# A change to a kernel

A Trainium2 kernel in raw Bass. Each change is traced through the code before it is run; then its result is given, and at the end why.

## The inputs

From the reference program:

~~~python
D_MODEL = 1024
BATCH = 1
SEQ = 512
DEPTH = 2
CTX_LEN = 256
GRID_W = 64
HEAD_DIM = 64
GLA_HEADS = 4
GLA_DK = 32
GLA_DV = 64
GLA_RANK = 16
GLA_TAU = 16.0
GLA_CHUNK = 64
NAT_HEADS = 4
NAT_WIN_ROWS = 8
NAT_WIN_COLS = 16
SWA_Q_HEADS = 8
SWA_KV_HEADS = 2
SWA_WINDOW = 128
SWA_BLOCK = SWA_WINDOW
ROPE_BASE = 10000.0
N_EXPERTS = 16
EXPERT_FF = 1024
CAPACITY_FACTOR = 2
NORM_EPS = 1e-6
GLA_WIDTH = GLA_HEADS * GLA_DV
NAT_WIDTH = NAT_HEADS * HEAD_DIM
SWA_WIDTH = SWA_Q_HEADS * HEAD_DIM
MIX_WIDTH = GLA_WIDTH + NAT_WIDTH + SWA_WIDTH
KV_WIDTHS = (GLA_HEADS * GLA_DK, GLA_WIDTH, GLA_RANK, GLA_RANK, NAT_WIDTH, NAT_WIDTH, SWA_KV_HEADS * HEAD_DIM, SWA_KV_HEADS * HEAD_DIM)
Q_WIDTHS = (GLA_HEADS * GLA_DK, GLA_WIDTH, NAT_WIDTH, SWA_WIDTH)
KV_WIDTH = sum(KV_WIDTHS)
IN_WIDTH = KV_WIDTH + sum(Q_WIDTHS)
kernel_name = 'hybrid_dit_gla_natten_swa_ecmoe'
_drawn_inputs = setup_inputs
def setup_inputs(seed: int = 0) -> dict:
    key = jax.random.key(seed)
    ks = jax.random.split(key, 18)
    def nrm(k, shape, scale):
        return jax.random.normal(k, shape, jnp.float32) * scale
    return {
        'x': nrm(ks[0], (BATCH, SEQ, D_MODEL), 1.0),
        'c': nrm(ks[1], (BATCH, D_MODEL), 1.0),
        'ctx': nrm(ks[2], (BATCH, CTX_LEN, D_MODEL), 1.0),
        'c_ctx': nrm(ks[3], (D_MODEL,), 1.0),
        'w_mod': nrm(ks[4], (DEPTH, D_MODEL, 6 * D_MODEL), 0.5 * D_MODEL ** -0.5),
        'b_mod': nrm(ks[5], (DEPTH, 6 * D_MODEL), 0.02),
        'norm_gains': 1.0 + nrm(ks[6], (DEPTH, 4, D_MODEL), 0.05),
        'w_in': nrm(ks[7], (DEPTH, D_MODEL, IN_WIDTH), D_MODEL ** -0.5),
        'w_out': nrm(ks[8], (DEPTH, MIX_WIDTH, D_MODEL), MIX_WIDTH ** -0.5),
        'gla_a_up': nrm(ks[9], (DEPTH, 2, GLA_RANK, GLA_HEADS * GLA_DK), GLA_RANK ** -0.5),
        'gla_a_bias': 1.0 + nrm(ks[10], (DEPTH, 2, GLA_HEADS * GLA_DK), 0.5),
        'gla_norm': 1.0 + nrm(ks[11], (DEPTH, GLA_DV), 0.05),
        'nat_rpb': nrm(ks[12], (DEPTH, NAT_HEADS, 2 * NAT_WIN_ROWS - 1, 2 * NAT_WIN_COLS - 1), 0.02),
        'swa_sink': nrm(ks[13], (DEPTH, SWA_Q_HEADS), 0.5),
        'w_router': nrm(ks[14], (DEPTH, D_MODEL, N_EXPERTS), D_MODEL ** -0.5),
        'w_gate': nrm(ks[15], (DEPTH, N_EXPERTS, D_MODEL, EXPERT_FF), D_MODEL ** -0.5),
        'w_up': nrm(ks[16], (DEPTH, N_EXPERTS, D_MODEL, EXPERT_FF), D_MODEL ** -0.5),
        'w_down': nrm(ks[17], (DEPTH, N_EXPERTS, EXPERT_FF, D_MODEL), EXPERT_FF ** -0.5),
    }
def setup_inputs(seed=0):
    import zlib
    import numpy as np
    out = dict(_drawn_inputs(seed))
    spreads = {}
    factors = {'nat_rpb': 8.0, 'swa_sink': 8.0}
    for name, (base, spread) in spreads.items():
        noise = np.random.default_rng([zlib.crc32(name.encode()), seed]).standard_normal(out[name].shape)
        drawn = base * np.exp(spread * noise) if base else spread * noise
        out[name] = __import__('jax').numpy.asarray(drawn.astype(out[name].dtype))
    for name, factor in factors.items():
        out[name] = (out[name] * factor).astype(out[name].dtype)
    return out
~~~

## The kernel

This version passes the check below. Parts that the changes do not touch are left out, as marked.

~~~python
import concourse.bass as bass
from concourse import mybir
from contextlib import ExitStack
P = 128
D = 1024
KC = D // P
LAT, CTX = 512, 256
TOK = LAT + CTX
NLT, NCT = LAT // P, CTX // P
NT = NLT + NCT
DEPTH = 2
GRID_W = 64
# ... lines 13 to 70 left out
GK, GQ, NQ, NK, SK, SQ, AL = 0, 1, 2, 4, 6, 7, 11
# ... lines 72 to 74 left out
C_ID, C_MF, C_MB, C_COS, C_SIN, C_ROT, C_HM, C_SUM = 0, 128, 256, 384, 896, 1408, 1536, 1540
# ... lines 76 to 79 left out
PER = {"z": 2, "z_out": 2, "softplus": 2, "scan": 12, "totc": 2, "ke_arg": 2, "ke_exp": 2, "ke": 2,
       "tot_exp": 1, "keT": 3, "keT_out": 1, "dSm": 10, "dS": 5, "state": 10, "rope": 5, "rot": 5,
       "q_arg": 6, "q_exp": 6, "qk": 6, "gla_ms": 1, "gla_rms": 1, "gate_silu": 1, "gate_gain": 1 + NT,
       "gla_o": 1, "router_in": 1, "router_parts": 2, "router_sb": 2,
       "logits": 1, "logit_sub": 1, "logit_exp": 1, "aff": 1, "affT": 1, "picked": 1, "vals": 1, "pickedT": 2, "ptok": 1, "comb": 1 + NLT, "acc": NCT + 1,
       "proj": 2 * NT + 29, "proj_out": 2 * NT + 29, "scores": NT, "masked": NT, "A": NT, "o": NT, "o_out": NT,
# ... lines 86 to 100 left out
def before(name, l, half):
    return sum(PASSES[name][:2 * l + (half == "f")])
def bass_hybrid_dit(nc, x_all, cvec, consts, band_d, iotarow_d, params_d, nat_bias, wstream, xkeep, xn_lat, xn_ctx, acc_lat, acc_ctx, out):
# ... lines 104 to 108 left out
    V, S, T = nc.vector, nc.scalar, nc.tensor
    ctx = ExitStack()
    with ctx:
        def sb(name, n, dt=f32):
            return ctx.enter_context(nc.sbuf_tensor(name, [P, n], dt))
# ... lines 114 to 126 left out
        ps = ctx.enter_context(nc.psum_tensor("ps", [P, 8 * 512], f32))
        def bank(b, n=512, at=0):
            return ps[:, b * 512 + at:b * 512 + at + n]
        def v3(ap, a):
            return ap.rearrange("p (a b) -> p a b", a=a)
        ident = cst[:, C_ID:C_ID + P]
        X = v3(big[:, 0:NT * D], NT)
        GROW = v3(big[:, NT * D:NT * D + 2 * D], 2)
        XN = v3(big[:, 8 * D:8 * D + NT * D], NT)
        FM = v3(big[:, 0:NFM * TOK], NFM)
# ... lines 137 to 139 left out
        ACC = v3(hT[:, :], NT)
# ... lines 141 to 145 left out
        rs = small[:, 16:16 + 12]
# ... lines 147 to 158 left out
        KW = 5 * P
        BIAS = [w(3 * NAT_KEYS * i, 3 * NAT_KEYS) for i in range(2)]
        PR = [w(1536 + KW * i, KW) for i in range(6)]
        PTP = [v3(w(1536 + 6 * KW + 2 * KW * i, 2 * KW), 2) for i in range(2)]
# ... lines 163 to 182 left out
        PT_L, PT_C = [take(512) for _ in range(2)], [take(256) for _ in range(2)]
# ... lines 184 to 191 left out
        YL = [take(512) for _ in range(2)]
# ... lines 193 to 196 left out
        SQUARES, GAIN_X = w(tokens_at, D), w(tokens_at + D, D)
        GROW_F = [w(picked_at + D, D), w(picked_at, D)]
# ... lines 199 to 214 left out
        X_CTX = v3(hT[:, 0:NCT * D], NCT)
        NORM = [big[:, NT * D + t * P:NT * D + (t + 1) * P] for t in range(NLT)] + [hT[:, (NCT * KC + c) * P:(NCT * KC + c + 1) * P] for c in range(NCT)]
        sems = {}
        def sem(name):
            if name not in sems:
                sems[name] = ctx.enter_context(nc.semaphore(name))
            return sems[name]
# ... lines 222 to 252 left out
        def tiles(l):
            return [4, 5, 0, 1, 2, 3] if l < DEPTH - 1 else [0, 1, 2, 3]
# ... lines 255 to 288 left out
        def in_layer(l, p):
            return 0 <= p < pairs(l)
        def is_lat(l, p):
            return in_layer(l, p) and kind_of(l, p)[3] > 0
        def is_mid(l, p):
            return in_layer(l, p) and kind_of(l, p)[3] == 3 * P
        def lat_upto(l, p):
            return sum(is_lat(k, q) for k in range(l + 1) for q in range(pairs(k) if k < l else p + 1))
        def mid_upto(l, p):
            return sum(is_mid(k, q) for k in range(l + 1) for q in range(pairs(k) if k < l else p + 1))
        def head_scores(p, nl):
            s0 = 1536 * (p % 2)
            if not nl:
                return ps[:, s0:s0 + 1024].rearrange("p (j c) -> p j c", j=2)[:, :, 0:CTX]
            a = s0 + 384 - nl
            return ps[:, a:a + 2 * (512 + nl)].rearrange("p (j c) -> p j c", j=2)[:, :, 0:nl + CTX]
# ... lines 305 to 310 left out
        T4, T5, PV, RT = bank(6), v3(bank(7, 256), 2), bank(7, P, 256), bank(7, P, 384)
        def stats(p):
            at_ = 8960 + 16 * (p % 4)
            return {n: w(at_ + 2 * i, 2) for i, n in enumerate(("max", "neg", "sum", "sink", "den", "recip"))}
        STEPS = NT - 1
        F_ORD, B_ORD = [4, 5, 0, 1, 2, 3], [5, 4, 3, 2, 1, 0]
        ZERO_DMAS = 16 * NT
        C_ZERO, ONES_SET = 1, 2
        SUMMED = [NLT, NLT + 1, 1]
# ... lines 320 to 325 stand in the diff
            return 32 * i + 32 * PAIRS * l
        def mod_steps(l, units_done):
            return (2 * KC * units_done) if l == 0 else 2 * KC * len(MOD_DVE[0]) + KC * units_done
        def mod_vectors(l, r):
# ... lines 330 to 337 left out
        def _(sp):
# ... lines 339 to 341 left out
            def used(n):
# ... lines 343 to 345 left out
                elif kind == "m":
                    sp.wait_ge(sem("modrow"), mod_place(k))
                elif kind == "out":
                    sp.wait_ge(sem("wo"), len(tiles(l)) + l * PER["wo"])
# ... lines 350 to 353 left out
            for t in range(NT):
                sp.dma_start(X[:, t, :], x_all[t * P:(t + 1) * P, :]).then_inc(sem(f"x_in{t}"), 16)
# ... lines 356 to 361 left out
            for l in range(DEPTH):
                for j in range(SLOTS):
                    if j < RING:
                        used(last_in(l, turned(l, j)))
                    elif j == SLOTS - 2:
# ... lines 367 to 399 left out
            for t in range(NLT):
                sp.wait_ge(sem("x_ready"), t + 1 + (DEPTH - 1) * NLT)
                sp.dma_start(out[t * P:(t + 1) * P, :], X[:, t, :]).then_inc(sem("stored"), 16)
            sp.wait_ge(sem("stored"), 16 * NLT)
        @block.gpsimd
        def _(pool):
# ... lines 406 to 416 left out
            for l in range(DEPTH):
                us = units(l)
                if l:
                    for t in range(NLT):
                        pool.wait_ge(sem("x_ready"), t + 1)
                        pool.dma_start(xkeep[t * P:(t + 1) * P, :], X[:, t, :]).then_inc(sem("x_saved"), 16)
# ... lines 423 to 443 left out
                pool.memset(BAND[:, 3 * P:3 * P + CTX], 0.0).then_inc(sem("pool_set"), 1)
# ... lines 445 to 453 left out
                for q in range(pairs(l)):
                    pool.wait_ge(sem("recip"), q + 1 + l * PER["recip"])
                    if q >= 2:
                        pool.wait_ge(sem("pv"), q - 1 + l * PER["pv"])
# ... lines 458 to 467 left out
                pool.wait_ge(sem("pv"), pairs(l) + l * PER["pv"])
                for t in tiles(l):
                    src = x_all if l == 0 else xkeep
                    pool.dma_start(X[:, t, :], src[t * P:(t + 1) * P, :]).then_inc(sem(f"x_rows{t}"), 16)
                for i, t in enumerate(tiles(l)):
                    pool.wait_ge(sem("x_mid"), i + 1 + l * PER["x_mid"])
                    pool.wait_ge(sem("xn"), i + 1 + before("xn", l, "f"))
                    pool.dma_start(xkeep[t * P:(t + 1) * P, :], X[:, t, :]).then_inc(sem("x_saved"), 16)
# ... lines 476 to 491 left out
                pool.wait_ge(sem("xn_saved"), 16 * (len(tiles(l)) + l * NT))
# ... lines 493 to 495 left out
                def scatter_add(n):
                    pool.wait_ge(sem("yev"), n + 1)
                    pool.wait_ge(sem("added"), ZERO_DMAS + 32 * n)
                    pool.indirect_dma_start(acc_lat, bass.IndirectOffsetOnAxis(ap=add_l[:, n:n + 1], axis=0), YL[n % 2], None,
                                            compute_op=ALU.add).then_inc(sem("added"), 16)
                    pool.indirect_dma_start(acc_ctx, bass.IndirectOffsetOnAxis(ap=add_c[:, n:n + 1], axis=0), YC[n % 2][:, 0:D // 4], None,
                                            compute_op=ALU.add).then_inc(sem("added"), 16)
                def x_again():
# ... lines 504 to 509 left out
                    for t in range(NLT):
                        pool.dma_start(X[:, t, :], xkeep[t * P:(t + 1) * P, :]).then_inc(sem(f"x_rows{t}"), 16)
                if ctx_too:
# ... lines 513 to 526 left out
                    for t in tiles(l):
                        if t < NLT:
                            src = acc_lat[2 * P * t:2 * P * (t + 1), :].rearrange("(p h) c -> p (h c)", h=2)
                        else:
                            src = acc_ctx[4 * P * (t - NLT):4 * P * (t - NLT + 1), :].rearrange("(p h) c -> p (h c)", h=4)
                        pool.dma_start(XN[:, t, :], src).then_inc(sem(f"x_rows{t}"), 16)
# ... lines 533 to 540 left out
        def _(act):
# ... lines 542 to 548 left out
            def norm_square(l, half, i, t):
                if l and half == "a":
                    if t < NLT:
                        act.wait_ge(sem("x_ready"), t + 1 + (l - 1) * NLT)
# ... lines 553 to 557 left out
            def norm_scale(l, half, i, t):
                act.wait_ge(sem("rms"), i + 1 + before("rms", l, half))
                S.activation(XN[:, t, :], X[:, t, :], ACT.Copy, scale=rs[:, NT + t:NT + t + 1]).then_inc(sem("xn"), 1)
            def x_ctx():
                for k in range(KC):
                    act.wait_ge(sem("xT"), 2 * k + 2)
                    S.activation(hTv[:, k, LAT:TOK], bank(2 * (k % 2) + 1, CTX), ACT.Copy).then_inc(sem("h_ctx"), 1)
# ... lines 565 to 570 left out
            def project_out(l, unit, parts):
                n = n_items(l, unit)
                for dst, b, k, shape in parts:
                    act.wait_ge(sem("proj"), n + 1 + l * PER["proj"])
                    query = NQ <= b < NK or SQ <= b < AL
                    S.activation(dst, shape(bank(n % 4, k)), ACT.Copy, scale=SCALE if query else 1.0).then_inc(sem("proj_out"), 1)
# ... lines 577 to 600 left out
            def gla_keys(l):
                act.wait_ge(sem("keT"), 3 + l * PER["keT"])
                S.activation(w(GX, 12 * P), ps[:, 4 * 512:4 * 512 + 12 * P], ACT.Copy).then_inc(sem("keT_out"), 1)
# ... lines 604 to 611 left out
            def gla_rms(l):
                n = width(l) // P
                for i, t in enumerate(tiles(l)):
# ... lines 615 to 621 left out
            def modrow(g, row, src):
# ... lines 623 to 627 left out
                S.activation(row, src, ACT.Copy).then_inc(sem("modrow_out"), 1)
            def attend(l):
                def exponential(q, j):
                    t, kind, h, nl = kind_of(l, q)
                    st = stats(q)
                    act.wait_ge(sem("max"), q + 1 + l * PER["max"])
# ... lines 634 to 639 stand in the diff
                        act.wait_ge(sem("pv"), q - 1 + l * PER["pv"])
                    S.activation(PTP[q % 2][:, 1, 0:512], T4, ACT.Copy).then_inc(sem("pt1"), 1)
                for p in range(pairs(l) + 2):
                    if in_layer(l, p - 1):
# ... lines 644 to 649 stand in the diff
                            st = stats(p - 1)
                            S.activation(st["sink"], st["sink"], ACT.Exp).then_inc(sem("den"), 1)
                    if l == 0 and p == ATT_AT[-1]:
                        modrow(ATT_GROUP, MODROW, bank(2))
                    if p == pairs(l):
                        nt = width(l) // P
                        act.wait_ge(sem("glaT"), l + 1)
                        S.activation(hTv[:, 0:2, 0:nt * P], v3(ps[:, 0:2 * TOK], 2)[:, :, 0:nt * P], ACT.Copy).then_inc(sem("glaT_out"), 1)
            def gate_rows(l, half):
                n = 2 if l < DEPTH - 1 else 1
                act.wait_ge(sem("grow"), n + before("grow", l, half))
                S.activation(big[:, NT * D:NT * D + n * D], ps[:, 4 * 512:4 * 512 + n * D], ACT.Copy).then_inc(sem("grow_out"), 1)
            def post_att(l):
                ts = tiles(l)
                n = len(ts)
                turned = before("xT", l, "f") + (4 if l < DEPTH - 1 else 0)
                def h_part(k, wch, dst, src):
                    return S.activation(dst, src, ACT.Identity, scale=colv[:, 1, wch, 0, k:k + 1], bias=colv[:, 1, wch, 1, k:k + 1])
                act.wait_ge(sem("cols"), 2 * (2 * l + 1) + 2)
                for i, t in enumerate(ts):
                    act.wait_ge(sem("wo"), i + 1 + l * PER["wo"])
                    square(ps[:, (i % 2) * D:(i % 2) * D + D], SQUARES, ss[:, t:t + 1], "psq")
                    if i == 2 and l < DEPTH - 1:
                        for k in range(KC // 2):
                            act.wait_ge(sem("xT"), k // 2 + 1 + before("xT", l, "f"))
                            last = h_part(k, 1, hTv[:, k, LAT:TOK], bank(4 + k // 2, CTX, k % 2 * CTX))
# ... lines 676 to 686 left out
            def h_next(ks, third):
                at_, wch, b0 = ((LAT, 1, 4), (0, 0, 4), (2 * P, 0, 0))[third]
                for k in ks:
                    last = S.activation(hTv[:, k, at_:at_ + 2 * P], bank(b0, 2 * P, k * 2 * P), ACT.Identity,
                                        scale=colv[:, 0, wch, 0, k:k + 1], bias=colv[:, 0, wch, 1, k:k + 1])
# ... lines 692 to 699 stand in the diff
                else:
                    act.wait_ge(sem("comb"), 2 + t)
                    src = ps[:, (t % 2) * D:(t % 2) * D + D]
                square(src, SQUARES, ss[:, t:t + 1], "psq")
            def next_square(l, t):
                if t < NLT:
                    act.wait_ge(sem("x_ready"), t + 1 + l * NLT)
                    src = X[:, t, :]
                else:
                    act.wait_ge(sem("xc_ready"), t - NLT + 1)
                    src = X_CTX[:, t - NLT, :]
                square(src, SQUARES, ss[:, NT + t:NT + t + 1], "sq")
# ... lines 712 to 726 left out
            def post_last(l):
                S.activation(AFM[:, 15:16], ones[:, 0:1], ACT.Sqrt)
                for t in tiles(l):
                    output_square(l, t)
            def ffn(l):
                ctx_too = l < DEPTH - 1
                nt = len(tiles(l))
                act.wait_ge(sem("router_parts"), 1 + l * PER["router_parts"])
                if ctx_too:
                    S.activation(RPART[:, LAT:TOK], bank(7, CTX), ACT.Copy)
                S.activation(RPART[:, 0:3 * P], bank(6, 3 * P), ACT.Copy).then_inc(sem("router_sb"), 1)
                act.wait_ge(sem("router_parts"), 2 + l * PER["router_parts"])
                S.activation(RPART[:, 3 * P:LAT], bank(4, P), ACT.Copy).then_inc(sem("router_sb"), 1)
# ... lines 740 to 742 left out
                last = S.activation(GROW_F[0], ps[:, 2 * 512:4 * 512], ACT.Copy)
# ... lines 744 to 757 left out
                def outputs(i, e):
                    n = 2 * i + e
                    act.wait_ge(ffn_used[5], n + 1)
                    S.activation(YL[e], bank(6), ACT.Copy, scale=VALT[:, n:n + 1]).then_inc(sem("yev"), 1)
# ... lines 762 to 774 left out
                def expert(i, e, last_pair):
# ... lines 776 to 786 left out
                    else:
                        act.wait_ge(*unit_used(l, i * 2 + e, 5))
                        S.activation(YL[e][0:64, :], bank(3)[0:64, :], ACT.Copy)
                        S.activation(YL[1 - e][64:P, :], bank(3)[64:P, :], ACT.Copy).then_inc(sem("yev"), 1)
# ... lines 791 to 807 left out
            for l in range(DEPTH):
# ... lines 809 to 819 left out
                for t in range(NT):
                    act.wait_ge(sem("proj"), n + 1 + l * PER["proj"])
                    m = 256 if t < NLT else 512
                    S.activation(TM[:, t, TM_GV:TM_GV + m], bank(n % 4, m), ACT.Copy).then_inc(sem("proj_out"), 1)
                    n += 1
                for j in range(3):
                    act.wait_ge(sem("proj"), n + 1 + l * PER["proj"])
                    if j < 2:
                        S.activation(TM[:, 2 * j:2 * j + 2, TM_NV:TM_SV], v3(bank(n % 4), 2), ACT.Copy).then_inc(sem("proj_out"), 1)
                    else:
                        S.activation(NV_LAST, bank(n % 4, 2 * P), ACT.Copy).then_inc(sem("proj_out"), 1)
# ... lines 831 to 835 left out
                S.activation(router[:, :, 0:NE], v3(ringv[:, lap(ru)[0], KC * 384:KC * 400], KC), ACT.Copy).then_inc(sem("router_in"), 1)
                gg = width(l) // P
                for t in range(NT):
                    act.wait_ge(sem("proj"), n + 1 + l * PER["proj"])
                    m = 384 if t < gg else P
                    S.activation(TM[:, t, TM_SV:TM_SV + m], bank(n % 4, m), ACT.Copy).then_inc(sem("proj_out"), 1)
# ... lines 842 to 858 left out
        def _(dve):
            link = Chain(dve, "dve_chain")
# ... lines 861 to 867 left out
            def rms(l, half, i, t):
                dve.wait_ge(sem("sq"), i + 1 + before("sq", l, half))
                V.reciprocal(rs[:, NT + t:NT + t + 1], ss[:, NT + t:NT + t + 1]).then_inc(sem("rms"), 1)
            def mod_out(g, src):
# ... lines 872 to 876 left out
                V.tensor_tensor(v3(modc[:, l * 96 + a:l * 96 + a + n], n // 2), v3(src[:, 8 * n0:8 * n1], n // 2),
                                prm[:, b0:b0 + n // 2].unsqueeze(2).broadcast_to([P, n // 2, 2]), ALU.add).then_inc(sem("mod_out"), 1)
# ... lines 879 to 890 left out
            def h_lat():
                dve.wait_ge(sem("h_t"), KC)
                for k in range(KC):
                    V.tensor_scalar(hTv[:, k, 0:LAT], hTv[:, k, 0:LAT], colv[:, 0, 0, 0, k:k + 1], colv[:, 0, 0, 1, k:k + 1],
                                    ALU.mult, ALU.add).then_inc(sem("h_t"), 1)
# ... lines 896 to 918 left out
            def gla_decay(l):
# ... lines 920 to 924 left out
                for d in range(2):
                    V.tensor_scalar(E[d][:, LAT:TOK], bank(6, CTX, CTX * d), bias[d], None, ALU.add).then_inc(sem("z_out"), 1)
# ... lines 927 to 945 left out
            def gla_state(l):
# ... lines 947 to 957 left out
                def step(i):
# ... lines 959 to 964 left out
                    for d, order in enumerate((F_ORD, B_ORD)):
                        a, b = order[i], order[i + 1]
                        V.scalar_tensor_tensor(STATE[d][:, b, :], STATE[d][:, a, :], grs[:, 6 * d + a:6 * d + a + 1],
                                               bank(4 + i % 2, 256, 256 * d), ALU.mult, ALU.add).then_inc(sem("state"), 1)
# ... lines 969 to 974 left out
            def rope(l, i):
# ... lines 976 to 979 left out
                V.tensor_tensor(FM[:, b, 0:LAT], FM[:, b, 0:LAT], ROT, ALU.add).then_inc(sem("rope"), 1)
# ... lines 981 to 993 left out
            def gla_queries(l):
# ... lines 995 to 997 left out
                for d in range(2):
                    for i in range(3):
                        dve.wait_ge(sem("q_exp"), 3 * d + i + 1 + l * PER["q_exp"])
                        src = FM[:, GK, 0:n] if i == 1 else q
                        V.scalar_tensor_tensor(E[3 * d + i][:, 0:n], E[3 * d + i][:, 0:n], 1.0 if i == 1 else DK ** -0.5,
                                               src, ALU.mult, ALU.mult).then_inc(sem("qk"), 1)
                dve.wait_ge(sem("qk"), 6 + l * PER["qk"])
            def gla_out(l):
                ts = tiles(l)
                def output(i):
                    dve.wait_ge(sem("o"), i + 1 + l * PER["o"])
                    V.tensor_copy(glao[:, ts[i] * 256:(ts[i] + 1) * 256], bank(6 + i % 2, 256)).then_inc(sem("o_out"), 1)
                by_head = v3(ps[:, 0:GLA_H * 512], GLA_H)
                for i in range(len(ts)):
# ... lines 1012 to 1019 left out
                    V.tensor_tensor(A_SB[i % 2], A_SB[i % 2], A_TMP, ALU.add).then_inc(sem("A"), 1)
# ... lines 1021 to 1024 left out
            def attend(l):
# ... lines 1026 to 1028 left out
                def masks(p):
                    t, kind, h, nl = kind_of(l, p)
                    if kind == "n":
                        b = BIAS[h // 2]
                        return [b[:, 0:nl + CTX], b[:, NAT_KEYS:NAT_KEYS + CTX + nl]]
                    if t == 0:
                        return [BAND[:, P:3 * P + CTX], v3(BAND[:, CTX:6 * P + CTX], 2)[:, :, P:3 * P]]
                    if t == NLT - 1:
                        return [v3(BAND[:, 0:6 * P], 2)[:, :, 0:2 * P], BAND[:, 3 * P:5 * P + CTX]]
                    return [BAND[:, 0:3 * P + CTX], BAND[:, 3 * P:6 * P + CTX]]
                def masked_scores(p):
# ... lines 1040 to 1045 left out
                    for j, mask in enumerate(masks(p)):
                        dst, scores = PR[2 * (p % 3) + j][:, 0:nl + CTX], head_scores(p, nl)[:, j, :]
                        if len(mask.shape) == 3:
                            dst, scores = v3(dst, 2), v3(scores, 2)
                        last = V.tensor_tensor_reduce(dst, scores, mask, 1.0, -3.0e38, ALU.add, ALU.max, stats(p)["max"][:, j:j + 1])
                    link(last)
                def maxima(p):
# ... lines 1053 to 1057 left out
                    else:
                        link(V.reduce_max(st["max"], head_scores(p, nl), AX))
                    if kind == "s":
                        link(V.scalar_tensor_tensor(st["neg"], st["max"], -1.0, sinks(nsink[:, l * SWA_H:(l + 1) * SWA_H], h), ALU.mult, ALU.min))
                        p0 = l * PARAMS + P_SINK
                        V.tensor_tensor(st["sink"], sinks(prm[:, p0:p0 + SWA_H], h), st["neg"], ALU.add).then_inc(sem("max"), 1)
                    else:
                        V.tensor_scalar(st["neg"], st["max"], -1.0, None, ALU.mult).then_inc(sem("max"), 1)
                def first_turned(q):
# ... lines 1067 to 1076 stand in the diff
                def reciprocals(q):
                    st = stats(q)
                    dve.wait_ge(sem("exp"), 2 * q + 2 + l * PER["exp"])
                    den = st["sum"]
                    if kind_of(l, q)[1] == "s":
                        done = sum(kind_of(k, r)[1] == "s" for k in range(l + 1) for r in range(pairs(k) if k < l else q + 1))
                        dve.wait_ge(sem("den"), done)
                        link(V.tensor_tensor(st["den"], st["sum"], st["sink"], ALU.add))
                        den = st["den"]
                    V.reciprocal(st["recip"], den).then_inc(sem("recip"), 1)
                def mix(q):
                    t, kind, h, nl = kind_of(l, q)
                    dve.wait_ge(sem("pv"), q + 1 + l * PER["pv"])
                    r = RBC[q % 2]
                    link(V.tensor_copy(r, RT))
                    if kind == "n" and nl:
                        dst = by_column(hTv[:, 2 + h // 2, 0:LAT], False)[:, 16 * t:16 * (t + 1), :]
                        V.tensor_tensor(dst, by_column(PV, True), by_column(r, True), ALU.mult).then_inc(sem("mix"), 1)
                    else:
                        k = 2 + h // 2 if kind == "n" else 4 + h // 2
                        V.tensor_tensor(hTv[:, k, t * P:(t + 1) * P], PV, r, ALU.mult).then_inc(sem("mix"), 1)
# ... lines 1098 to 1104 stand in the diff
                    if in_layer(l, p - 2):
                        reciprocals(p - 2)
                    if p < pairs(l):
                        maxima(p)
# ... lines 1109 to 1123 left out
            def post_att(l):
                ts = tiles(l)
                n = len(ts)
                turned = before("xT", l, "f") + (4 if l < DEPTH - 1 else 0)
                def h_part(k, wch, dst, src):
                    return V.tensor_scalar(dst, src, colv[:, 1, wch, 0, k:k + 1], colv[:, 1, wch, 1, k:k + 1], ALU.mult, ALU.add)
# ... lines 1130 to 1134 left out
                for i, t in enumerate(ts):
# ... lines 1136 to 1141 left out
                    link(V.reciprocal(rs[:, t:t + 1], ss[:, t:t + 1]))
                    V.scalar_tensor_tensor(GAIN_X, ps[:, (i % 2) * D:(i % 2) * D + D], rs[:, t:t + 1], GROW[:, 0 if t < NLT else 1, :],
                                           ALU.mult, ALU.mult).then_inc(sem("y_used"), 1)
                    dve.wait_ge(sem("y_used"), i + 1 + before("y_used", l, "a"))
                    dve.wait_ge(sem(f"x_rows{t}"), X_BACK[l])
                    V.tensor_tensor(X[:, t, :], X[:, t, :], GAIN_X, ALU.add).then_inc(sem("x_mid"), 1)
# ... lines 1148 to 1167 left out
            def post_middle(l):
                def sums_ctx(c):
                    acc = v3(XN[:, NLT + c, :], 4)
                    V.tensor_tensor(acc, acc, v3(ps[:, 0:4 * 512], 4)[:, :, c * CTX:(c + 1) * CTX], ALU.add).then_inc(sem("acc"), 1)
                def new_x(i):
                    t = tiles(l)[i]
                    dve.wait_ge(sem("psq"), i + 1 + before("psq", l, "f"))
                    link(V.reciprocal(rs[:, t:t + 1], ss[:, t:t + 1]))
                    if t < NLT:
                        src = XN[:, t, :] if t in SUMMED else ps[:, (t % 2) * D:(t % 2) * D + D]
                        V.scalar_tensor_tensor(XN[:, t, :], src, rs[:, t:t + 1], GROW_F[0], ALU.mult, ALU.mult)\
                            .then_inc(sem("y_used"), 1)
                        dve.wait_ge(sem("y_used"), t + 1 + before("y_used", l, "f"))
                        dve.wait_ge(sem(f"x_rows{t}"), X_AGAIN[l])
                        V.tensor_tensor(X[:, t, :], X[:, t, :], XN[:, t, :], ALU.add).then_inc(sem("x_ready"), 1)
                    else:
                        link(V.scalar_tensor_tensor(XN[:, t, :], XN[:, t, :], rs[:, t:t + 1], GROW_F[1], ALU.mult, ALU.mult))
                        V.tensor_tensor(X_CTX[:, t - NLT, :], X_CTX[:, t - NLT, :], XN[:, t, :], ALU.add).then_inc(sem("xc_ready"), 1)
                def normal(i):
                    t = tiles(l)[i]
                    dve.wait_ge(sem("sq"), i + 1 + before("sq", l + 1, "a"))
                    link(V.reciprocal(rs[:, NT + t:NT + t + 1], ss[:, NT + t:NT + t + 1]))
                    V.tensor_scalar(NORM[t], ident, rs[:, NT + t:NT + t + 1], None, ALU.mult).then_inc(sem("xn"), 1)
                for t in range(NLT, NT):
                    dve.wait_ge(sem(f"x_rows{t}"), ACC_READ_CTX)
                dve.wait_ge(sem("comb"), 1)
# ... lines 1194 to 1200 left out
                dve.wait_ge(sem("comb"), 3)
                V.tensor_tensor(XN[:, 1, :], XN[:, 1, :], ps[:, D:2 * D], ALU.add).then_inc(sem("acc"), 1)
# ... lines 1203 to 1212 left out
                dve.wait_ge(sem("xT"), 2 + before("xT", l + 1, "a"))
                h_next(range(KC // 2), 1)
                dve.wait_ge(sem("xT"), 3 + before("xT", l + 1, "a"))
# ... lines 1216 to 1237 stand in the diff
                for q in range(4):
                    V.memset(PART[32 * q:32 * q + 32, 0:1], float(q // 2))
                    last = V.memset(PART[32 * q:32 * q + 32, 1:2], float(q))
                link(last)
# ... lines 1242 to 1244 left out
                link(V.reduce_max(st[:, 0:nt], lg, AX))
                V.tensor_tensor(LOG[:, 0:nt, :], lg, st[:, 0:nt].unsqueeze(2).broadcast_to([P, nt, NE]), ALU.subtract)\
                    .then_inc(sem("logit_sub"), 1)
                link(V.memset(AFF, -1.0))
                dve.wait_ge(sem("logit_exp"), 1 + l * PER["logit_exp"])
                link(V.reduce_sum(st[:, 8:8 + nt], LOG[:, 0:nt, :], AX))
                link(V.reciprocal(st[:, 8:8 + nt], st[:, 8:8 + nt]))
# ... lines 1252 to 1260 left out
                link(V.tensor_copy(a[0], ps[0:m, 7 * 512:7 * 512 + 2 * P]))
                for r in range(CAP_L // 8):
                    sl = slice(8 * r, 8 * r + 8)
                    src, dst = a[r % 2], a[(r + 1) % 2]
                    link(V.max(VALS[0:m, sl], src))
                    found = V.max_index(idxu[0:m, sl], VALS[0:m, sl], src)
                    link(V.match_replace(dst, VALS[0:m, sl], src, -1.0) if r + 1 < CAP_L // 8 else found)
                wide = [(0, 2, slice(0, CAP_L)), (32, 2, slice(None, None, -1))] + ([(64, 1, slice(0, CAP_C))] if ctx_too else [])
                for src, dst, done in ((VALS, VALW, "vals"), (idxu, IDXW, "picked")):
                    for r0, n, order in wide:
                        picks = src[r0:r0 + NE, order].rearrange("p (t c) -> p t c", t=n).unsqueeze(2).broadcast_to([NE, n, 4, 32])
# ... lines 1272 to 1276 left out
                link(V.tensor_copy(part, val_t[:, :, 32:32 + NE]))
# ... lines 1278 to 1309 left out
            def ffn(l):
# ... lines 1311 to 1335 left out
                def add(i, begins):
                    for c in range(per):
                        t, half = tiles(l)[c // 2], c % 2
                        dve.wait_ge(sem("comb"), i * per + (c + 1 + l * PER["comb"]))
                        d = ACC[:, t, half * 512:half * 512 + 512]
                        if begins:
                            V.tensor_copy(d, bank(COMB_BANKS[c % 3])).then_inc(sem("acc"), 1)
                        else:
                            V.tensor_tensor(d, d, bank(COMB_BANKS[c % 3]), ALU.add).then_inc(sem("acc"), 1)
# ... lines 1345 to 1367 left out
                def closing(i, e):
                    dve.wait_ge(sem("table_in"), 48)
                    V.tensor_scalar(PT_L[0], IOTAR, IDXT[:, NE - 1:NE], None, ALU.is_equal)
                    V.tensor_scalar(PT_C[0], IOTAR[:, 0:CTX], IDXT[:, 32 + NE - 1:32 + NE], None, ALU.is_equal).then_inc(sem("ptok"), 1)
# ... lines 1372 to 1389 left out
                if not ctx_too:
                    dve.wait_ge(sem("acc"), LAST_ACC)
# ... lines 1392 to 1424 left out
        def _(pe):
# ... lines 1426 to 1522 left out
            def gla_z(l):
                pe.wait_ge(sem("proj_out"), n_items(l, 1) + l * PER["proj_out"])
                for d in range(2):
                    aup = prm[:, l * PARAMS + P_AUP + d * P:l * PARAMS + P_AUP + (d + 1) * P]
                    T.matmul(bank(4 + d), aup, FM[:, AL, 0:LAT], start=True, stop=True)
                    T.matmul(bank(6, CTX, CTX * d), aup, FM[:, AL, LAT:TOK], start=True, stop=True).then_inc(sem("z"), 1)
# ... lines 1529 to 1553 left out
            def gla_out(l):
# ... lines 1555 to 1558 left out
                ts = tiles(l)
# ... lines 1560 to 1584 left out
            def attend(l):
# ... lines 1586 to 1596 left out
                def scores_local(p):
# ... lines 1598 to 1603 left out
                    T.matmul(both[:, 0, nl + P:nl + CTX], q[0], k[0][:, LAT + P:TOK], start=True, stop=True).then_inc(sem("even_c1"), 1)
# ... lines 1605 to 1620 left out
                def turn_first(q):
                    lat = is_lat(l, q)
                    pe.wait_ge(sem("exp"), 2 * q + (1 if lat else 2) + l * PER["exp"])
                    if q:
                        pe.wait_ge(sem("pt0"), q + l * PER["pt0"])
# ... lines 1626 to 1629 left out
                    for j in range(4):
                        src = PR[2 * (q % 3)][:, j * P:(j + 1) * P] if lat else PR[2 * (q % 3) + j // 2][:, (j % 2) * P:(j % 2 + 1) * P]
                        last = T.transpose(T4[:, j * P:(j + 1) * P], src, ident)
                    last.then_inc(sem("turn0"), 1)
                def turn_second(q):
                    pe.wait_ge(sem("exp"), 2 * q + 2 + l * PER["exp"])
                    pe.wait_ge(sem("pt0"), q + 1 + l * PER["pt0"])
# ... lines 1637 to 1648 left out
                def products(q):
                    pe.wait_ge(sem("pt0"), q + 1 + l * PER["pt0"])
# ... lines 1651 to 1663 left out
                    T.transpose(RT, RWIDE[q % 2], ident).then_inc(sem("pv"), 1)
# ... lines 1665 to 1724 left out
            def w_out(l):
                ctx_too = l < DEPTH - 1
                for i in range(1, len(tiles(l))):
                    if i >= 2:
                        pe.wait_ge(sem("y_used"), i - 1 + before("y_used", l, "a"))
# ... lines 1730 to 1774 left out
            def keep_busy(n):
                for _ in range(n):
                    T.matmul(bank(6), ident, cst[:, C_COS:C_COS + LAT], start=True, stop=True)
            def route(l):
                for t in [t for t in sorted(tiles(l)) if t != 3] + [3]:
# ... lines 1780 to 1784 left out
                for j in range(2):
                    last = T.transpose(ps[0:m, 7 * 512 + j * P:7 * 512 + (j + 1) * P], AFF[:, j, 0:m], ident)
# ... lines 1787 to 1791 left out
                for t in range(2):
                    last = T.transpose(bank(4, m, t * m), VALW[0:m, t * P:(t + 1) * P], ident[0:m, 0:m])
                last.then_inc(sem("pickedT"), 1)
                pe.wait_ge(sem("picked"), 1 + l * PER["picked"])
                for t in range(2):
                    last = T.transpose(bank(5, m, t * m), IDXW[0:m, t * P:(t + 1) * P], ident[0:m, 0:m])
                last.then_inc(sem("pickedT"), 1)
                keep_busy((4, 3)[l])
            def ffn(l):
                ctx_too = l < DEPTH - 1
                nt = len(tiles(l))
                per = 2 * nt
                def combine(i, cs, wait_hid=None):
                    for c in cs:
                        t, half = tiles(l)[c // 2], c % 2
                        if c >= 3:
                            pe.wait_ge(sem("acc"), i * per + (c - 2 + l * PER["acc"]))
                        elif c == 1 and wait_hid is not None:
                            pe.wait_ge(sem("hid"), wait_hid)
                        ob = bank(COMB_BANKS[c % 3])
                        last = T.matmul(ob, PT_L[half][:, t * P:(t + 1) * P], YL[half], start=True, stop=True)
                        last.then_inc(sem("comb"), 1)
                def combine_ctx():
                    pe.wait_ge(sem("ptok"), 1)
                    pe.wait_ge(sem("yev_ctx"), 1)
                    for c in range(NCT):
                        for q in range(4):
# ... lines 1819 to 1824 stand in the diff
                    if closing:
                        pe.wait_ge(sem("xs_ctx"), i * 2 + (e + 1))
                    elif not ctx_too and e and not first:
                        pe.wait_ge(sem("acc"), i * per + l * PER["acc"])
# ... lines 1829 to 1864 left out
                    elif ctx_too:
# ... lines 1866 to 1875 left out
                        up_lat(3).then_inc(sem("up_lat"), 1)
                        up_ctx(2).then_inc(ffn_used[2], 1)
                        up_ctx(3).then_inc(ffn_used[3], 1)
                    else:
# ... lines 1880 to 1885 stand in the diff
                        combine(i - 1, range(per), i * 2 + (e + 1 + l * NE))
                    if not closing:
                        pe.wait_ge(sem("ht"), i * 2 + (e + 1 + l * NE))
                    if e or l or not first:
# ... lines 1890 to 1915 left out
                    elif ctx_too:
# ... lines 1917 to 1936 left out
                        for e in range(2):
                            expert(i, e, False, False)
                for e in range(2):
                    expert(PAIRS - 1, e, False, True)
# ... lines 1941 to 1954 stand in the diff
                    if t == 0:
                        pe.wait_ge(sem("acc"), NCT)
                    elif t == 2:
                        pe.wait_ge(sem("y_used"), 1 + before("y_used", l, "f"))
                    elif t == 3:
                        pe.wait_ge(sem("acc"), NCT + 1)
                    if not summed:
                        pe.wait_ge(sem(f"x_rows{t}"), ACC_READ)
                        for h in range(2):
                            T.matmul(bank(2 * (t % 2) + h), ident, XN[:, t, h * 512:(h + 1) * 512], start=True, stop=False)
                    if t == 0:
                        pe.wait_ge(sem("yev"), NE)
                    for h in range(2):
                        r = slice(64 * h, 64 * h + 64)
                        last = T.matmul(bank(2 * (t % 2) + h), PT_L[0][r, t * P:(t + 1) * P], YL[1][r, :], start=summed, stop=True)
                    last.then_inc(sem("comb"), 1)
                def turn_next(i, b0):
                    t = tiles(l)[i]
                    pe.wait_ge(sem("xn"), i + 1 + before("xn", l + 1, "a"))
                    src = X[:, t, :] if t < NLT else X_CTX[:, t - NLT, :]
                    return [T.matmul(bank(b0, P, k * 2 * P + i % 2 * P), src[:, k * P:(k + 1) * P], NORM[t], start=True, stop=True) for k in range(KC)]
# ... lines 1976 to 1985 left out
                pe.wait_ge(sem("y_used"), NLT + before("y_used", l, "f"))
# ... lines 1987 to 2132 left out
~~~

## The check

Each version is built for the chip and then run in the instruction-level simulator with its race detector on. The run must end, and the outputs must be finite and agree with the reference within bounds. A version can fail by a data race, a semaphore race, a deadlock, NaN or inf, wrong values, a read of memory that it has not written, or a refusal by the build. The simulator fills memory that was never written with NaN and refuses most reads of bytes that still belong to an earlier tile.

## Change 1, to the kernel above

~~~diff
--- before.py
+++ after.py
@@ -320,6 +320,9 @@
         def acc_total(l):
             return len(tiles(l)) * 2 * PAIRS
         COMB_BANKS = (7, 0, 1)
+        LAST_BANKS = (4, 6, 0, 2)
+        def last_sums(t):
+            return ps[:, LAST_BANKS[t] * 512:LAST_BANKS[t] * 512 + D]
         X_BACK, ACC_READ, X_AGAIN, ACC_READ_CTX = (16, 64), 32, (48, 80), 48
         LAST_COMB, LAST_ACC = PER["comb"] + (PAIRS - 1) * 2 * NLT, PER["acc"] + (PAIRS - 1) * 2 * NLT
         def fetched(l, i):
@@ -634,6 +637,11 @@
                     dst = PR[2 * (q % 3) + j][:, 0:nl + CTX]
                     S.activation(dst, dst if nl else head_scores(q, nl)[:, j, :], ACT.Exp, bias=st["neg"][:, j:j + 1],
                                  accum_out=st["sum"][:, j:j + 1]).then_inc(sem("exp"), 1)
+                def both_turned(q):
+                    act.wait_ge(sem("turn0"), q + 1 + l * PER["turn0"])
+                    if q >= 2:
+                        act.wait_ge(sem("pv"), q - 1 + l * PER["pv"])
+                    S.activation(PTP[q % 2][:, :, 0:CTX], v3(T4, 2), ACT.Copy).then_inc(sem("pt0"), 1)
                 def second_turned(q):
                     act.wait_ge(sem("turn1"), lat_upto(l, q))
                     if q >= 2:
@@ -644,6 +652,8 @@
                         exponential(p - 1, 0)
                     if is_lat(l, p - 2):
                         second_turned(p - 2)
+                    elif in_layer(l, p - 2):
+                        both_turned(p - 2)
                     if in_layer(l, p - 1):
                         exponential(p - 1, 1)
                         if kind_of(l, p - 1)[1] == "s":
@@ -692,8 +702,8 @@
                 return last
             def output_square(l, t):
                 if l == DEPTH - 1:
-                    act.wait_ge(sem("acc"), LAST_ACC + t + 1)
-                    src = ACC[:, t, :]
+                    act.wait_ge(sem("comb"), LAST_COMB + t + 1)
+                    src = last_sums(t)
                 elif t in SUMMED:
                     act.wait_ge(sem("acc"), SUMMED.index(t) + 1)
                     src = XN[:, t, :]
@@ -1067,10 +1077,7 @@
                     dve.wait_ge(sem("turn0"), q + 1 + l * PER["turn0"])
                     if q >= 2:
                         dve.wait_ge(sem("pv"), q - 1 + l * PER["pv"])
-                    if is_lat(l, q):
-                        V.tensor_copy(PTP[q % 2][:, 0, 0:512], T4).then_inc(sem("pt0"), 1)
-                    else:
-                        V.tensor_copy(PTP[q % 2][:, :, 0:CTX], v3(T4, 2)).then_inc(sem("pt0"), 1)
+                    V.tensor_copy(PTP[q % 2][:, 0, 0:512], T4).then_inc(sem("pt0"), 1)
                 def fifth_turned(q):
                     dve.wait_ge(sem("pv"), q + l * PER["pv"])
                     V.tensor_copy(PTP[q % 2][:, :, 512:KW], T5).then_inc(sem("pt5"), 1)
@@ -1098,7 +1105,7 @@
                 for p in range(pairs(l) + 4):
                     if is_mid(l, p - 3):
                         fifth_turned(p - 3)
-                    if in_layer(l, p - 2):
+                    if is_lat(l, p - 2):
                         first_turned(p - 2)
                     if in_layer(l, p - 4):
                         mix(p - 4)
@@ -1216,22 +1223,12 @@
                 h_next(range(KC // 2), 2)
             def post_last(l):
                 ts = tiles(l)
-                def last_add(i):
-                    t = ts[i]
-                    dve.wait_ge(sem("comb"), LAST_COMB + i + 1)
-                    c = 2 * (i % 2)
-                    V.tensor_tensor(ACC[:, t, :], ACC[:, t, :], ps[:, c * 512:c * 512 + D], ALU.add).then_inc(sem("acc"), 1)
-                last_add(0)
-                last_add(1)
                 for i, t in enumerate(ts):
                     dve.wait_ge(sem("psq"), i + 1 + before("psq", l, "f"))
                     link(V.reciprocal(rs[:, t:t + 1], ss[:, t:t + 1]))
-                    link(V.scalar_tensor_tensor(GAIN_X, ACC[:, t, :], rs[:, t:t + 1], GROW_F[0], ALU.mult, ALU.mult))
+                    link(V.scalar_tensor_tensor(GAIN_X, last_sums(t), rs[:, t:t + 1], GROW_F[0], ALU.mult, ALU.mult))
                     dve.wait_ge(sem(f"x_rows{t}"), X_AGAIN[l])
                     V.tensor_tensor(X[:, t, :], X[:, t, :], GAIN_X, ALU.add).then_inc(sem("x_ready"), 1)
-                    dve.wait_ge(sem("x_ready"), t + 1 + l * NLT)
-                    if i + 2 < len(ts):
-                        last_add(i + 2)
             def route(l):
                 nt = len(tiles(l))
                 ctx_too = l < DEPTH - 1
@@ -1819,6 +1816,13 @@
                             r = slice(32 * q, 32 * q + 32)
                             last = T.matmul(bank(q, CTX, c * CTX), PT_C[0][r, c * P:(c + 1) * P], YC[1][r, 0:D // 4], start=True, stop=True)
                     last.then_inc(sem("comb"), 1)
+                def sums_so_far(t):
+                    for h in range(2):
+                        T.matmul(bank(LAST_BANKS[t] + h), ident, ACC[:, t, h * 512:(h + 1) * 512], start=True, stop=False)
+                def last_pair_sums(t):
+                    for h in range(2):
+                        last = T.matmul(bank(LAST_BANKS[t] + h), PT_L[h][:, t * P:(t + 1) * P], YL[h], start=False, stop=True)
+                    last.then_inc(sem("comb"), 1)
                 def expert(i, e, first, last_pair):
                     closing = ctx_too and last_pair and e == 1
                     pe.wait_ge(sem("xs"), i * 2 + (e + 1 + l * NE))
@@ -1880,6 +1884,9 @@
                         for j in range(4):
                             unit_in(j)
                             up_lat(j).then_inc(used(j), 1)
+                            if e and last_pair and j in (1, 3):
+                                pe.wait_ge(sem("acc"), LAST_ACC)
+                                sums_so_far((1, 0)[j // 2])
                     if not ctx_too and e == 0 and not first:
                         pe.wait_ge(sem("yev"), i * 2 + l * NE)
                         pe.wait_ge(sem("ptok"), i + l * PER["ptok"])
@@ -1941,14 +1948,14 @@
                 if ctx_too:
                     last_middle(l)
                 else:
+                    sums_so_far(2)
                     pe.wait_ge(sem("yev"), NE + l * NE)
                     pe.wait_ge(sem("ptok"), PAIRS + l * PER["ptok"])
-                    for i, t in enumerate(tiles(l)):
-                        if i >= 2:
-                            pe.wait_ge(sem("acc"), LAST_ACC + i - 1)
-                        for h in range(2):
-                            last = T.matmul(bank(2 * (i % 2) + h), PT_L[h][:, t * P:(t + 1) * P], YL[h], start=True, stop=True)
-                        last.then_inc(sem("comb"), 1)
+                    last_pair_sums(0)
+                    last_pair_sums(1)
+                    sums_so_far(3)
+                    last_pair_sums(2)
+                    last_pair_sums(3)
             def last_middle(l):
                 def whole(t):
                     summed = t in SUMMED
~~~

### Trace

1. Hunks in order.
 - Constants: `LAST_BANKS = (4, 6, 0, 2)`. `last_sums(t)` is two banks: t=0 is 4-5, t=1 is 6-7, t=2 is 0-1, t=3 is 2-3.
 - ScalarE attention: new `both_turned`, which waits `turn0` and `pv`, reads T4 (bank 6), writes `PTP[q % 2][:, :, 0:CTX]` and increments `pt0`. It is called at p-2 for pairs without latent keys.
 - `output_square`, last layer: waits `comb` instead of `acc`, and reads PSUM instead of ACC.
 - VectorE attention: `first_turned` now serves only `is_lat` pairs.
 - `post_last`: `last_add` goes, with its `comb` waits, its `acc` increments and the `x_ready` wait. `GAIN_X` is made from PSUM.
 - PE: `sums_so_far` (ident times ACC, start=True, stop=False) and `last_pair_sums` (start=False, stop=True, `comb` +1).
 - PE, last expert: `sums_so_far(1)` after `up_lat(1)`, and `sums_so_far(0)` after `up_lat(3)`.
 - PE tail: sums 2, waits, pair sums 0 and 1, sums 3, pair sums 2 and 3.

2. Operands of `both_turned`. T4 is 512 fp32 columns, so `v3(T4, 2)` is [P,2,256]. The destination `[:, :, 0:256]` of a [P,2,640] view has the same shape. ScalarE may read PSUM. It is the copy VectorE made before, with both waits carried over.

3. Can `pt0`, now incremented from two engines, be met by the wrong increment? `turn_first(q)` has `if q: pe.wait_ge(sem("pt0"), q + ...)`. So q=1 transposes only after increment 1, and `turn0` reaches 2 only after that. Whichever engine copies pair 1 waits for `turn0` >= 2. The last pair follows the same rule, and increment n+1 is always caused after increment n. At a change from context pairs to latent ones the handover runs through PE. The count stays one per pair, because `is_lat` and `elif in_layer` split the pairs.

4. Coverage at the ends. ScalarE runs p in `range(pairs(l) + 2)`. At p=0 and 1, p-2 is negative and neither branch fires. At p=2 pair 0 is copied, and at p=pairs+1 pair pairs-1 is. VectorE's loop is longer and skips context pairs.

5. Deadlock on ScalarE? At iteration p, `both_turned(p-2)` stands before `exponential(p-1, 1)`. `turn_first(p-2)` needs `exp` at 2(p-2)+2 for a context pair, and both of those exponentials were issued in iteration p-1. `second_turned(p-2)` waits in the same place for `turn1`, and `turn_second` itself needs `pt0` at q+1, so the context wait asks for an earlier PE point than a latent pair does. `pv` at q-1 concerns pair q-2. PE's loop order is left out; no printed line makes `turn_first(p-2)` need `exponential(p-1, 1)`.

6. PTP reuse where engines alternate. A write for q waits `pv` >= q-1, which is products of q-2, the last reader of that slot. That also covers the earlier writer, since products waited for its `pt0`. T4 is rewritten only after the `pt0` of its copy.

7. VectorE loses the `turn0` wait for context pairs. Did it protect PR, which has three slots? `masked_scores(p)` would overwrite pair p-3, read by `turn_first(p-3)`. It needs PE's scores of p, and the Trainium skill's TensorE page says matmuls start and complete in program order, so scores issued after `turn_first(p-3)` cover it. `mix(p-4)` also waits `pv` >= p-3. The waits at the head of `masked_scores` and PE's order are left out, so this is likely rather than closed by a printed line.

8. Counts in the last layer. `per` is 8. Combines for pairs 0 to 6 give 56 `comb` and 56 `acc`. LAST_COMB is PER["comb"]+56 with PER["comb"]=5: `combine_ctx` once and `whole` four times in layer 0. LAST_ACC is 3+56, and layer 0's `acc` is NCT+1=3. The four `last_pair_sums` bring `comb` to LAST_COMB+1..+4, in the order t=0,1,2,3 that `output_square` waits for. No printed wait needs `acc` above LAST_ACC after the removal.

9. ACC ready before PE reads it? `pe.wait_ge(sem("acc"), LAST_ACC)` precedes `sums_so_far(1)`, and adds of pair 6 were triggered by combines in expert e=0 of the last pair. VectorE's adds do not depend on the last expert's e=1 up work. ACC is not written afterwards.

10. Do open sums in 6-7 and 4-5 survive the last expert? In the non-context path the down result is printed as `bank(3)[0:64, :]` and `bank(3)[64:P, :]`; `outputs`, with n = 2*i+e and no layer offset, reads bank 6 and feeds the scatter-adds of layer 0. Combine uses 7, 0, 1, and runs only for e == 0. The wait `elif not ctx_too and e and not first` for `acc` shows that e=1 touches combine banks; a parity choice that leaves 4-5 to e=0 is only a guess. The up banks are left out. No printed line writes 4, 5, 6 or 7 between the sums and `last_pair_sums`.

11. Banks 0-1 and 2-3. `sums_so_far(2)` comes before the `yev` wait, but after the last expert's PE work, which has `pe.wait_ge(sem("ht"), ...)` and the acc wait. Hidden activations must have been made from the gate and up sums by then, and pair 6's combine readers are done. Bank 3 is still being copied to YL then, but `sums_so_far(3)` follows the `yev` wait NE + l*NE.

12. Accumulation flags. Each bank gets one start=True over all 128 partitions and 512 columns, then one start=False over the same shape. The PSUM page limits the `first_mm` clear to its own bank, so other banks' starts do not disturb an open group. Arithmetic is the old addition in another place. ident and ACC are fp32, 512 columns, one bank per matmul.

13. PSUM collisions at the tail. ScalarE squares banks 4-5 after `comb` +1, VectorE reads them after `psq`, and PE is then on 6-7, 0-1 or 2-3. No two engines share a bank at once, and no bank is rewritten.

14. `GAIN_X` is single, and the `x_ready` wait after the add is gone. Can t=1's write pass t=0's read? Between them stands `link(V.reciprocal(...))`, a chained op issued after the add. VectorE is strict FIFO, and the next product starts after that reciprocal has completed, which is behind the add. The add's read of `GAIN_X` still follows a `link`. The product has one tensor input from PSUM, which is legal.

15. Weighing. The semaphore split, the counts and the tail's bank ownership close. The riskiest new access is `sums_so_far` opening 6-7 and 4-5 inside the last expert. The printed lines that support it are the bank-3 output and the `acc` wait at LAST_ACC; the up banks are unseen. No printed line gives a fault, so the version is expected to pass.

Verdict before the run: it passes the check (chance of passing: 80 in 100).

### Result

The version passed the check. It also gave the right result on a Trainium2 chip.

## Why change 1 passed

A near version failed with a data race:

~~~text
PsumBankConflict: PSUM bank conflict (core 0): Activation READ(ps) and the earlier DVE READ(ps) both use PSUM bank 4, partitions 0-31, and nothing orders them: the earlier instruction is DVE instruction #1593 and engine Activation is only synchronized with DVE instructions through #1592.
Prior Instruction I-5236 : DVE TensorTensor wait:S[comb]>=62 out=[dt.float32@hT_set:[[6144, 128], [1, 1024]]] in=[dt.float32@ps_set+2048:[[4096, 128], [1, 1024]], dt.float32@work_set+7936:[[10752, 128], [1, 1024]]] op=AluOpType.mult  update:S[y_used]++1
[cut]
~~~

From that version to this one:

~~~diff
--- before.py
+++ after.py
@@ -1224,16 +1224,10 @@
             def post_last(l):
                 ts = tiles(l)
-                def gained(t):
-                    dve.wait_ge(sem("comb"), LAST_COMB + t + 1)
-                    V.tensor_tensor(ACC[:, t, :], last_sums(t), GROW_F[0], ALU.mult).then_inc(sem("y_used"), 1)
-                gained(0)
                 for i, t in enumerate(ts):
-                    if i + 1 < len(ts):
-                        gained(t + 1)
                     dve.wait_ge(sem("psq"), i + 1 + before("psq", l, "f"))
                     link(V.reciprocal(rs[:, t:t + 1], ss[:, t:t + 1]))
-                    dve.wait_ge(sem("y_used"), i + 1 + before("y_used", l, "f"))
+                    link(V.scalar_tensor_tensor(GAIN_X, last_sums(t), rs[:, t:t + 1], GROW_F[0], ALU.mult, ALU.mult))
                     dve.wait_ge(sem(f"x_rows{t}"), X_AGAIN[l])
-                    V.scalar_tensor_tensor(X[:, t, :], ACC[:, t, :], rs[:, t:t + 1], X[:, t, :], ALU.mult, ALU.add).then_inc(sem("x_ready"), 1)
+                    V.tensor_tensor(X[:, t, :], X[:, t, :], GAIN_X, ALU.add).then_inc(sem("x_ready"), 1)
             def route(l):
                 nt = len(tiles(l))
~~~

The easiest break is the two readers of one sum. ScalarE's `output_square` waits `comb` at `LAST_COMB + t + 1` and squares `last_sums(t)`; VectorE then reads the same two banks for `GAIN_X`. In this version that read stands behind `dve.wait_ge(sem("psq"), i + 1 + before("psq", l, "f"))`, which ScalarE's square of that tile increments, so the reads take turns. No later matmul rewrites those banks, since `LAST_BANKS` gives each tile its own pair.

The near version multiplied `last_sums(t)` by `GROW_F[0]` in `gained(t)`, behind `comb` alone. Its message names the pair: I-5236, a DVE TensorTensor with `wait:S[comb]>=62`, reading `ps_set+2048`, against an Activation read of bank 4. Here 62 is LAST_COMB 61 plus 1, for t=0, and 2048 is 4 x 512, bank 4. Both engines were released by the same `comb` value and nothing ordered them.

The deciding rule is in the message and in the Trainium skill's PSUM page alike: two different engines on one bank and quadrant collide, two reads included. The page reports error 1004 and mostly wrong data for such reads. The near version on a chip: not run.

The trace in hindsight. Step 13 decided it: ScalarE squares after `comb`, VectorE reads after `psq`, so no bank has two engines at once. The near version's message confirms that these are the waits that matter, and its 62 confirms step 8's count of 5 + 56 + 1. Step 7 rested on the left-out head of `masked_scores` and on PE's order; step 10 guessed at the up banks ("a parity choice"); step 5 did not see PE's attention order. The pass settles these three for the simulator, and the chip run gave the right result. The weighing named `sums_so_far` as riskiest, while the near failure lay in the read order of step 13.

To carry over. When a consumer moves from an SBUF copy to reading PSUM directly, check that every pair of engines reading one bank is ordered with each other, since a shared wait on the producing matmul does not order two readers.
